# A change to a kernel

A Trainium2 kernel in Tile. Each change is traced through the code before it is run; then its result is given, and at the end why.

## The inputs

From the reference program:

~~~python
D_MODEL = 1024
BATCH = 1
SEQ = 2048
DEPTH = 1
CTX_LEN = 256
GRID_W = 64
D_MIX = D_MODEL
D_S5 = D_MIX // 2
D_HY = D_MIX - D_S5
S5_GROUP = 16
S5_GROUPS = D_S5 // S5_GROUP
S5_STATE = 64
S5_DT_MIN = 1e-3
S5_DT_MAX = 1e-1
HY_ORDER = 2
HY_BANDS = 16
HY_EMB = 1 + 2 * HY_BANDS
HY_FILTER_HIDDEN = 64
HY_DECAY_TARGET = 1e-2
HY_FAST_DECAY = 0.3
HY_SLOW_DECAY = 1.5
SHORT_CONV = 3
D_FF = 4 * D_MODEL
N_MOD = 6
POS_BASE = 10000.0
EPS = 1e-6
kernel_name = "hymba_s5_hyena_prefix_dit_block"
_first_inputs = setup_inputs
_narrow_inputs = setup_inputs
~~~

The reference program's inputs, by name, type and shape:

~~~text
x: float32 [1, 2048, 1024]
c: float32 [1, 1024]
ctx: float32 [1, 256, 1024]
c_ctx: float32 [1024]
ada_w: float32 [1, 1024, 6144]
ada_b: float32 [1, 6144]
norm1_g: float32 [1, 1024]
w_in: float32 [1, 1024, 2048]
s5_a_re: float32 [1, 2, 32, 64]
s5_a_im: float32 [1, 2, 32, 64]
s5_log_step: float32 [1, 2, 32]
s5_b_re: float32 [1, 2, 32, 64, 16]
s5_b_im: float32 [1, 2, 32, 64, 16]
s5_c_re: float32 [1, 2, 32, 16, 64]
s5_c_im: float32 [1, 2, 32, 16, 64]
s5_d: float32 [1, 512]
s5_glu_w: float32 [1, 512, 1024]
s5_glu_b: float32 [1, 1024]
hy_conv_w: float32 [1, 3, 1536]
hy_conv_b: float32 [1, 1536]
hy_f_w1: float32 [1, 33, 64]
hy_f_b1: float32 [1, 64]
hy_f_w2: float32 [1, 64, 64]
hy_f_b2: float32 [1, 64]
hy_f_freq: float32 [1, 64]
hy_f_w3: float32 [1, 64, 2048]
hy_decay: float32 [1, 2, 512]
hy_bias: float32 [1, 2, 512]
mix_g_s5: float32 [1, 512]
mix_g_hy: float32 [1, 512]
w_out: float32 [1, 1024, 1024]
norm2_g: float32 [1, 1024]
mlp_w1: float32 [1, 1024, 4096]
mlp_w2: float32 [1, 4096, 1024]
final_g: float32 [1024]
~~~

## The kernel

This version passes the check below. Parts that the changes do not touch are left out, as marked.

~~~python
import math
from contextlib import ExitStack
import numpy as np
import concourse.bass as bass
import concourse.tile as tile
from concourse import mybir
F32 = mybir.dt.float32
F32R = mybir.dt.float32r
I32 = mybir.dt.int32
AF = mybir.ActivationFunctionType
ALU = mybir.AluOpType
ADD, SUB, MUL, MAX, MIN = ALU.add, ALU.subtract, ALU.mult, ALU.max, ALU.min
SEQ, D, CTX, DFF = 2048, 1024, 256, 4096
NT = 16
HP = 0
ZP = -2000
ZSH = 0.8
HSH = 1.0
S5S = 0.85
WM = 1
FP = 0
FSH = 1.0
NS = 50
XB = 2
VB = 2
ASH = 0.9
OWP = 0
S5P = 0
AP = -2000
POOL_GP = 2
SWS = 0.8
SWP = 0
CWB = 2
MAGIC = 12582912.0
# ... lines 35 to 39 left out
PI_CLAMP = 3.1415925
TWO_PI = 2 * PI_CLAMP
def _tables():
# ... lines 43 to 47 left out
    def enc(p):
        ang = (p[:, None].astype(f) * omega[None, :]).astype(np.float64)
        return np.concatenate([np.sin(ang), np.cos(ang)], axis=-1).astype(f)
    c["posrow"] = np.tile(enc(np.arange(32)), (4, 1))
# ... lines 52 to 67 left out
    N = 4096
    k1 = np.arange(32)
    def st1(n1v, kk):
        th = 2 * np.pi * ((n1v * kk) % 64) / 64
        return np.cos(th), -np.sin(th)
    def rows(n1v):
        o = np.zeros((2, 32))
        for kk in k1:
            re, im = st1(n1v, kk)
            o[0, kk] = re
            o[1, kk] = im if kk else st1(n1v, 32)[0]
        return o
# ... lines 80 to 85 left out
    d1 = np.zeros((2, 2, 2, 32, 2, 2, 32))
# ... lines 87 to 136 left out
    return c
def dap(t, off, dims):
    return bass.AP(tensor=t.tensor, offset=t.offset + off, ap=dims)
class Build:
    def __init__(self, nc, tc, es, I, out, dbg=None, stop=None):
        self.nc, self.tc, self.es, self.I, self.out = nc, tc, es, I, out
        self.dbg = dbg or {}
        self.stop = stop
        self.const = es.enter_context(tc.tile_pool(name="const", bufs=1))
        self.dram = es.enter_context(tc.tile_pool(name="dram", bufs=1, space=bass.MemoryType.DRAM))
    def banks(self, name, **tags):
        assert sum(tags.values()) <= 8
        pool = self.tc.tile_pool(name=name, bufs=1, space=bass.MemoryType.PSUM, reuse_waits="tile")
        self.tags = tags
        return pool
    def ps(self, tag, cols=512):
        return self.psum.tile([128, 512], F32, tag=tag, name=tag, bufs=self.tags[tag])[:, 0:cols]
    def load(self, out, in_):
        self.nc.sync.dma_start(out=out, in_=in_)
    def split(self, h, l, src, leng=None):
        nc = self.nc
        nc.scalar.copy(out=h, in_=src)
        (leng or nc.gpsimd).tensor_tensor(out=l, in0=src, in1=h.bitcast(F32), op=SUB)
    def mm3(self, out, ah, al, bh, bl, start, stop):
        mm = self.nc.tensor.matmul
        mm(out=out, lhsT=ah, rhs=bh, start=start, stop=False)
        mm(out=out, lhsT=ah, rhs=bl, start=False, stop=False)
        mm(out=out, lhsT=al, rhs=bh, start=False, stop=stop)
    def token_rows(self, t, jj):
        return dap(t, jj * D, [[16 * D, 4], [64 * D, 32], [1, D]])
    def columns(self, pool, rows):
        nc, n = self.nc, sum(c for _, c in rows)
        R = pool.tile([n, 128], F32, name="R")
        r = 0
        for nm, c in rows:
            self.load(R[r:r + c, :], dap(self.I[nm], 0, [[128, c], [1, 128]]))
            r += c
        return R
    def turned(self, R, n):
        nc = self.nc
        p = self.ps("tr")
        nc.tensor.transpose(p[:, 0:n], R, self.ident[0:n, 0:n])
        col = self.const.tile([128, n], F32, name="col")
        nc.vector.tensor_copy(out=col, in_=p[:, 0:n])
        return col
    def setup(self):
        nc, I, const = self.nc, self.I, self.const
        R = self.columns(const, [("c", 8), ("c_ctx", 8)])
        self.ident = const.tile([128, 128], F32, name="ident")
        self.load(self.ident, I["ident"])
        th = const.tile([16, 128], F32, name="th")
        nc.scalar.activation(out=th, in_=R, func=AF.Tanh, scale=0.5)
        nc.vector.scalar_tensor_tensor(out=th, in0=th, scalar=1.0, in1=R, op0=ADD, op1=MUL)
        nc.vector.tensor_scalar(out=th, in0=th, scalar1=0.5, scalar2=None, op0=MUL)
        p = self.ps("tr")
        nc.tensor.transpose(p[:, 0:16], th, self.ident[0:16, 0:16])
        self.cc = const.tile([128, 8, 2], F32, name="cc")
        nc.vector.tensor_copy(out=self.cc.rearrange("p k v -> p v k"),
                              in_=p[:, 0:16].rearrange("p (v k) -> p v k", v=2))
    def setup_rest(self):
        nc, I, const = self.nc, self.I, self.const
        self.ones = const.tile([128, 128], F32, name="ones")
        nc.vector.memset(self.ones, 1.0)
        self.mhalf = const.tile([128, 1], F32, name="mhalf")
        nc.vector.memset(self.mhalf, -0.5)
        R = self.columns(const, [("norm1_g", 8), ("norm2_g", 8), ("mix_g_s5", 4), ("mix_g_hy", 4), ("s5_glu_b", 8),
                                 ("ada_b", 48)])
        self.col = self.turned(R, 80)
    def setup_last(self):
        I, const = self.I, self.const
        self.posrow = const.tile([128, 512], F32, name="posrow")
        self.load(self.posrow, I["posrow"])
        self.s1 = const.tile([128, 2, 128], F32, name="s1")
        self.load(self.s1, I["s1"])
        self.fin = const.tile([128, 2, 128], F32, name="fin")
        self.load(self.fin, I["fin"])
    def ada_first(self, pool):
        nc, I = self.nc, self.I
        mod = self.const.tile([128, 2, 16], F32, name="mod1")
        self.gs1 = self.const.tile([128, 2, 8], F32, name="gs1")
        for hf in range(2):
            hs = slice(8 * hf, 8 * hf + 8)
            pp = [self.ps("u") for _ in range(2)]
            for k in range(8):
                t = pool.tile([128, 1024], F32, tag="ada", name="ada", bufs=3)
                self.load(t, I["ada_w"][0, k * 128:(k + 1) * 128, 1024 * hf:1024 * hf + 1024])
                for n in range(2):
                    nc.tensor.matmul(out=pp[n][0:2], lhsT=self.cc[:, k, :], rhs=t[:, n * 512:n * 512 + 512],
                                     start=(k == 0), stop=(k == 7))
            row = pool.tile([2, 1024], F32, tag="row", name="row", bufs=1)
            for n in range(2):
                nc.scalar.copy(out=row[:, n * 512:n * 512 + 512], in_=pp[n][0:2])
            p = self.ps("tr")
            for m in range(8):
                nc.tensor.transpose(p[:, 2 * m:2 * m + 2], row[:, m * 128:m * 128 + 128], self.ident[0:2, 0:2])
            for v in range(2):
                nc.vector.tensor_tensor(out=mod[:, v, hs], in0=p[:, v:16:2], in1=self.col[:, 32 + 8 * hf:40 + 8 * hf],
                                        op=ADD)
                if hf:
                    nc.vector.scalar_tensor_tensor(out=self.gs1[:, v], in0=mod[:, v, hs], scalar=1.0,
                                                   in1=self.col[:, 0:8], op0=ADD, op1=MUL)
        self.shift1 = mod[:, :, 0:8]
    def ada_rest(self, pool):
        nc, I = self.nc, self.I
        self.SGATE = self.dram.tile([2, 1024], F32, name="SGATE")
        mod = self.const.tile([128, 16], F32, name="mod2")
        for blk in range(4):
            acc = pool.tile([128, 1024], F32, tag="aacc", name="aacc", bufs=1)
            for k in range(8):
                t = pool.tile([128, 1024], F32, tag="ada", name="ada", bufs=2)
                self.load(t, I["ada_w"][0, k * 128:(k + 1) * 128, 1024 * (blk + 2):1024 * (blk + 3)])
                if k == 0:
                    nc.vector.tensor_scalar(out=acc, in0=t, scalar1=self.cc[:, k, 0:1], scalar2=None, op0=MUL)
                else:
                    nc.vector.scalar_tensor_tensor(out=acc, in0=t, scalar=self.cc[:, k, 0:1], in1=acc,
                                                   op0=MUL, op1=ADD)
                yield
            if blk in (0, 3):
                row = pool.tile([1, 1024], F32, tag="ada", name="grow", bufs=2)
                self.load(row, dap(I["ada_b"], 1024 * (blk + 2), [[1024, 1], [1, 1024]]))
                for n in range(2):
                    ns = slice(n * 512, n * 512 + 512)
                    p = self.ps("s5")
                    nc.tensor.matmul(out=p[0:1], lhsT=self.ones[:, 0:1], rhs=acc[:, ns], start=True, stop=True)
                    nc.vector.tensor_tensor(out=row[:, ns], in0=p[0:1], in1=row[:, ns], op=ADD)
                self.load(self.SGATE[blk // 3:blk // 3 + 1], row)
            else:
                o = 8 * (blk - 1)
                p = self.ps("s5")
                for m in range(8):
                    nc.tensor.matmul(out=p[:, m:m + 1], lhsT=acc[:, m * 128:128 + m * 128],
                                     rhs=self.ones[:, 0:1], start=True, stop=True)
                nc.vector.tensor_tensor(out=mod[:, o:o + 8], in0=p[:, 0:8], in1=self.col[:, 56 + o:64 + o], op=ADD)
        self.shift2 = mod[:, 0:8]
        self.gs2 = self.const.tile([128, 8], F32, name="gs2")
        nc.vector.scalar_tensor_tensor(out=self.gs2, in0=mod[:, 8:16], scalar=1.0, in1=self.col[:, 8:16],
                                       op0=ADD, op1=MUL)
    def gates(self):
        self.gate1, self.gate2 = [self.late.tile([128, 1024], F32, name=f"gate{i}") for i in range(2)]
        for i, g in enumerate((self.gate1, self.gate2)):
            self.load(g, dap(self.SGATE, 1024 * i, [[0, 128], [1, 1024]]))
    def sin_reduced(self, pool, out_list, psum, bt, ft):
        nc = self.nc
        x = pool.tile([128, 512], F32, tag="f", name="sx", bufs=3)
        k = pool.tile([128, 512], F32, tag="fk", name="sk", bufs=1)
        nc.scalar.activation(out=x, in_=psum, func=AF.Identity, scale=ft, bias=bt)
        nc.vector.tensor_scalar(out=k, in0=x, scalar1=MAGIC, scalar2=None, op0=ADD)
        nc.vector.scalar_tensor_tensor(out=x, in0=k, scalar=MAGIC, in1=x, op0=SUB, op1=SUB)
        for dst, sl, view in out_list:
            nc.scalar.activation(out=dst, in_=view(x[sl]), func=AF.Sin, scale=-TWO_PI)
    def filters(self, pool):
        nc, I = self.nc, self.I
        w1 = pool.tile([66, 128], F32, name="w1")
        w2 = pool.tile([128, 128], F32, name="w2")
# ... lines 291 to 294 left out
        R = pool.tile([3, 2, 64], F32, name="v3")
# ... lines 296 to 298 left out
        for blk in range(4):
            emb = pool.tile([66, 512], F32, tag=("fe", "win")[blk // 3], name="emb", bufs=3 - blk // 3)
# ... lines 301 to 305 left out
        vt = pool.tile([128, 3], F32, name="vt")
        nc.vector.tensor_scalar(out=vt[:, 0:1], in0=v3[:, 0:1], scalar1=1.0 / (2 * math.pi), scalar2=None, op0=MUL)
        nc.vector.tensor_scalar(out=vt[:, 1:3], in0=v3[:, 1:3], scalar1=vt[:, 0:1], scalar2=None, op0=MUL)
        hb = pool.tile([128, 32, 128], F32, name="hb")
        nc.gpsimd.memset(hb[0:64, :, 64:128], 0.0)
        nc.gpsimd.memset(hb[64:128, :, 0:64], 0.0)
        for blk in range(4):
            if blk:
                self.load(embs[blk], I["emb"][:, blk * 512:blk * 512 + 512])
            p = self.ps("sn")
            nc.tensor.matmul(out=p, lhsT=w1, rhs=embs[blk], start=True, stop=True)
            h1 = pool.tile([128, 512], F32, tag="win", name="h1", bufs=2)
            self.sin_reduced(pool, [(h1, slice(0, 128), lambda a: a)], p, vt[:, 1:2], vt[:, 0:1])
            p = self.ps("sn")
            nc.tensor.matmul(out=p, lhsT=w2, rhs=h1, start=True, stop=True)
            vw = lambda a: a.rearrange("p (q m) -> p q m", m=64)
            self.sin_reduced(pool, [(hb[0:64, blk * 8:blk * 8 + 8, 0:64], slice(0, 64), vw),
                                    (hb[64:128, blk * 8:blk * 8 + 8, 64:128], slice(64, 128), vw)],
                             p, vt[:, 2:3], vt[:, 0:1])
            if blk == 0:
                nc.vector.memset(hb[64:128, 0, 64:65], 0.0)
        w3 = pool.tile([128, 2, 512], F32, name="w3")
        for d in range(2):
            self.load(w3[64 * d:64 * d + 64], dap(I["hy_f_w3"], d * 512, [[2048, 64], [1024, 2], [1, 512]]))
        dec = pool.tile([128, 2, 512], F32, name="dec")
        self.load(dec, dap(I["hy_decay"], 0, [[0, 128], [512, 2], [1, 512]]))
        nc.vector.scalar_tensor_tensor(out=dec.rearrange("p a b -> p (a b)"), in0=dec.rearrange("p a b -> p (a b)"),
                                       scalar=-1.0, in1=dec.rearrange("p a b -> p (a b)"), op0=MUL, op1=MAX)
        tneg = pool.tile([128, 32], F32, name="tneg")
        self.load(tneg, I["tneg"])
        d1 = pool.tile([128, 2, 128], F32, name="d1")
        self.load(d1, I["d1"])
        yield
        self.SF = []
        for o in range(2):
            SF = self.dram.tile([4, 32, 32, 512], F32, name=f"SF{o}")
            self.SF.append(SF)
            SFw = SF.rearrange("a k q c -> (a k) q c")
            for q in range(32):
                p = self.ps(("f1", "sn")[q % 2])
                nc.tensor.matmul(out=p, lhsT=hb[:, q, :], rhs=w3[:, o, :], start=True, stop=True)
                win = pool.tile([128, 512], F32, tag="win", name="win", bufs=2)
                nc.scalar.activation(out=win, in_=dec[:, o, :], func=AF.Exp, scale=tneg[:, q:q + 1])
                f = pool.tile([128, 512], F32, tag="f", name="f", bufs=3)
                nc.vector.tensor_tensor(out=f, in0=p, in1=win, op=MUL)
                if q == 0:
                    brow = pool.tile([1, 512], F32, tag="fk", name="brow", bufs=1)
                    self.load(brow, dap(I["hy_bias"], 512 * o, [[512, 1], [1, 512]]))
                    nc.vector.tensor_tensor(out=f[0:1, :], in0=f[0:1, :], in1=brow, op=ADD)
                p2 = self.ps(("f2", "u")[q % 2 if 32 * o + q < NS else 0])
                nc.tensor.matmul(out=p2, lhsT=d1[:, 0 if q == 0 else 1, :], rhs=f, start=True, stop=True)
                e = pool.tile([128, 512], F32, tag="fe", name="fe", bufs=3)
                nc.scalar.copy(out=e, in_=p2)
                self.load(SFw[:, q, :], e)
                yield
    def rstd(self, pool, ssq, n):
        nc = self.nc
        r = pool.tile([128, 1], F32, tag="rstd", name="rstd")
        nc.vector.tensor_scalar(out=r, in0=ssq, scalar1=1.0 / n, scalar2=1e-6, op0=MUL, op1=ADD)
        nc.gpsimd.tensor_tensor(out=r, in0=r, in1=self.mhalf, op=ALU.pow)
        return r
    def h_tile(self, pool, jj):
        nc = self.nc
        xt = pool.tile([128, 1024], F32, tag="xt", name="xt", bufs=self.xbufs)
        self.load(xt, self.token_rows(self.I["x"], jj))
        pc = pool.tile([128, 512], F32, tag="pc", name="pc")
        self.load(pc, dap(self.I["poscol"], jj * 512, [[16 * 512, 4], [0, 32], [1, 512]]))
        nc.gpsimd.tensor_tensor(out=xt[:, 0:512], in0=xt[:, 0:512], in1=self.posrow, op=ADD)
        nc.gpsimd.tensor_tensor(out=xt[:, 512:1024], in0=xt[:, 512:1024], in1=pc, op=ADD)
        return xt
    def normT(self, pool, xt, gs, sh, xs=None):
        nc = self.nc
        v = pool.tile([128, 8, 128], F32, tag="v", name="v", bufs=self.vbufs)
        ss = pool.tile([128, 1], F32, tag="ssq", name="ssq")
# ... lines 380 to 393 left out
    def proj_buffers(self):
        dram = self.dram
        self.SHN = dram.tile([NT, 128, 8, 128], F32, name="SHN")
        self.SG = [dram.tile([NT, 128, 512], F32, name=f"SG{o}") for o in range(2)]
        self.SA = [dram.tile([4, 32, 32, 512], F32, name=f"SA{o}") for o in range(2)]
        self.SU = dram.tile([512, 8, 288], F32, name="SU")
        self.SHALO = dram.tile([6, 128, 512], F32, name="SHALO")
        self.zrow = self.I["zrow"]
    def wblock(self, pool, blk, rpool):
        nc = self.nc
        hs, ls = [], []
        for k in range(8):
            raw = rpool.tile([128, 512], F32, tag="raw", name="raw", bufs=2)
            self.load(raw, self.I["w_in"][0, k * 128:k * 128 + 128, blk * 512:blk * 512 + 512])
            h = pool.tile([128, 512], F32R, tag="wh", name="wh", bufs=8)
            l = pool.tile([128, 512], F32R, tag="wl", name="wl", bufs=8)
            self.split(h, l, raw, leng=(nc.gpsimd, nc.vector)[k % 2])
            hs.append(h)
            ls.append(l)
        return hs, ls
    def cwblock(self, pool, blk):
        cw = pool.tile([128, 4, 512], F32, tag="cw", name="cw", bufs=CWB)
        self.load(cw[:, 0:3, :], dap(self.I["hy_conv_w"], blk * 512, [[0, 128], [1536, 3], [1, 512]]))
        self.load(cw[:, 3, :], dap(self.I["hy_conv_b"], blk * 512, [[0, 128], [1, 512]]))
        return cw
    def newHT(self, pool, n, bufs=2):
        return [pool.tile([128, 8, n], F32R, tag="hth", name="hth", bufs=bufs),
                pool.tile([128, 8, n], F32R, tag="htl", name="htl", bufs=bufs)]
    def splitHT(self, HT, c, v):
        sl = slice(c * 128, c * 128 + 128)
        for e, ks in ((self.nc.vector, slice(0, 4)), (self.nc.gpsimd, slice(4, 8))):
            self.split(HT[0][:, ks, sl], HT[1][:, ks, sl], v[:, ks], leng=e)
    def u_pass(self, pool, WU):
        nc, I = self.nc, self.I
        def proj(W, HT, m):
            p = self.ps("u", 256)
            sl = slice(m * 128, m * 128 + 128)
            for k in range(8):
                self.mm3(p, W[0][k][:, sl], W[1][k][:, sl], HT[0][:, k, :], HT[1][:, k, :], k == 0, k == 7)
            return p
        def umm(HT, dst):
            for m in range(4):
                p = proj(WU, HT, m)
                e = pool.tile([128, 256], F32, tag="ue", name="ue")
                nc.scalar.copy(out=e, in_=p)
                dst(m, e)
        def prep1(g):
            HT = self.newHT(pool, 256)
            for c in range(2):
                jj = 2 * g + c
                xt = self.h_tile(pool, jj)
                v = self.normT(pool, xt, self.gs1[:, 0], self.shift1[:, 0])
                self.load(self.SHN[jj], v)
                self.splitHT(HT, c, v)
            return HT
        def prepc():
            HT = self.newHT(pool, 256)
            for s in range(2):
                xt = pool.tile([128, 1024], F32, tag="xt", name="xt", bufs=self.xbufs)
                self.load(xt, dap(I["ctx"], s * 4 * D, [[D, 4], [8 * D, 32], [1, D]]))
                v = self.normT(pool, xt, self.gs1[:, 1], self.shift1[:, 1])
                self.splitHT(HT, s, v)
            return HT
        nxt = prep1(0)
        for g in range(8):
            HT = nxt
            nxt = prep1(g + 1) if g < 7 else prepc()
            h, j = divmod(2 * g, 8)
            def store(m, e):
                self.load(self.SU[m * 128:m * 128 + 128, j:j + 2, 32 + 128 * h:160 + 128 * h],
                          e.rearrange("p (j t) -> p j t", j=2))
# ... lines 465 to 467 left out
    def z_pass(self, pool, blks):
# ... lines 469 to 471 left out
        def finish(blk, jj, m2):
            s = st[blk].pop(("s", jj))
            o = pool.tile([128, 512], F32, tag="zo", name="zo", bufs=1)
            nc.vector.tensor_tensor(out=o, in0=s, in1=m2, op=ADD)
            if blk == 0:
                self.stage1(pool, o, jj, self.SA[0], ("pk", "pu"))
            else:
                self.load(self.SG[blk - 1][jj], o)
        def zconv(blk, jj, p):
            d = st[blk]
            m = []
            for i in range(3):
                late = i == 2 and jj == NT - 1
                t = pool.tile([128, 512], F32, tag="m2l" if late else f"m{i}", name=f"m{i}",
# ... lines 486 to 490 left out
            s = pool.tile([128, 512], F32, tag="s15" if last else "s", name="s", bufs=1 if last else 2)
# ... lines 492 to 508 left out
        def halo(blk, i, m):
            self.load(self.SHALO[2 * blk + i], m)
            sh = pool.tile([128, 512], F32, tag=f"sh{i}", name="sh", bufs=1)
            if i == 0:
                self.load(sh[32:128], self.SHALO[2 * blk, 0:96])
                self.load(sh[1:32], self.SHALO[2 * blk, 96:127])
                self.load(sh[0:1], self.zrow)
            else:
                self.load(sh[0:96], self.SHALO[2 * blk + 1, 32:128])
                self.load(sh[96:127], self.SHALO[2 * blk + 1, 1:32])
                self.load(sh[127:128], self.zrow)
            return sh
        def prep(jj):
            HT = self.newHT(pool, 128)
            v = pool.tile([128, 8, 128], F32, tag="v", name="v", bufs=1)
            self.load(v, self.SHN[jj])
            self.splitHT(HT, 0, v)
            return HT
        steps = [(blk, jj) for blk, _ in blks for jj in [NT - 1] + list(range(NT - 1))]
        makers = dict(blks)
        HT = prep(NT - 1)
        for i, (blk, jj) in enumerate(steps):
            if blk not in cw:
                cw[blk] = self.cwblock(pool, blk)
                W = makers[blk]()
# ... lines 534 to 539 left out
    def stage1(self, pool, u, jj, SA, tags):
        nc = self.nc
        SAw = SA.rearrange("a k q c -> (a k) q c")
        for b in range(2):
            p = self.ps(tags[b])
            nc.tensor.matmul(out=p, lhsT=self.s1[:, b, :], rhs=u, start=True, stop=True)
            e = pool.tile([128, 512], F32, tag="be", name="s1e", bufs=3)
            nc.scalar.copy(out=e, in_=p)
            self.load(SAw[:, 16 * b + jj, :], e)
    def conv_spectral(self, pool, o):
        nc, I = self.nc, self.I
        SB = self.dram.tile([4, 32, 32, 512], F32, name=f"SB{o}")
        SBw = SB.rearrange("a q k c -> (a q) k c")
        for k1 in range(32):
            fg = pool.tile([128, 256], F32, tag="fg", name="fg", bufs=3)
            self.load(fg, I["fg"][k1])
            a = pool.tile([128, 512], F32, tag="af", name="af", bufs=3)
            self.load(a, self.SF[o][:, k1])
            u = pool.tile([128, 512], F32, tag="au", name="au", bufs=3)
# ... lines 559 to 564 left out
            ka = pool.tile([128, 512], F32, tag="ka", name="ka")
            kb = pool.tile([128, 512], F32, tag="kb", name="kb")
# ... lines 567 to 574 left out
            m1 = pool.tile([128, 512], F32, tag="m1", name="m1")
            m2 = pool.tile([128, 512], F32, tag="m2", name="m2")
# ... lines 577 to 582 left out
            e = pool.tile([128, 512], F32, tag="be", name="be", bufs=3)
# ... lines 584 to 587 left out
    def conv_final(self, pool, o, jj):
        nc = self.nc
        p = self.ps(("pk", "z" if self.wide else "pk")[jj % 2])
        for b in range(2):
            t = pool.tile([128, 512], F32, tag="af", name="bq", bufs=3)
            self.load(t, self.SB[:, 16 * b + jj])
            nc.tensor.matmul(out=p, lhsT=self.fin[:, b, :], rhs=t, start=(b == 0), stop=(b == 1))
        g = pool.tile([128, 512], F32, tag="au", name="gx", bufs=3)
        self.load(g, self.SG[o][jj])
        z = pool.tile([128, 512], F32, tag="m1", name="zz")
        nc.vector.tensor_tensor(out=z, in0=p, in1=g, op=MUL)
        return z
    def exp_parts(self, pool, x, tag):
        nc = self.nc
        shp = [x.shape[0], x.shape[1]]
        k = pool.tile(shp, F32, name=tag + "k")
        q = pool.tile(shp, F32, name=tag + "q")
        ki = pool.tile(shp, I32, name=tag + "i")
# ... lines 606 to 615 left out
    def s5_params(self, pool, tmp):
        nc, I = self.nc, self.I
        TT, STT, TS = nc.vector.tensor_tensor, nc.vector.scalar_tensor_tensor, nc.vector.tensor_scalar
        T64 = lambda nm: tmp.tile([64, 64], F32, name=nm)
        ar, ai, ls = T64("ar"), T64("ai"), tmp.tile([64, 1], F32, name="ls")
# ... lines 621 to 624 left out
        step = tmp.tile([64, 1], F32, name="step")
# ... lines 626 to 630 left out
        E, EM = T64("E"), T64("EM")
# ... lines 632 to 640 left out
        sn, sh, cm = T64("sn"), T64("shalf"), T64("cm")
# ... lines 642 to 644 left out
        PR = tmp.tile([64, 20, 64], F32, tag="PR", name="PR", bufs=1)
        PI = tmp.tile([64, 20, 64], F32, tag="PI", name="PI", bufs=1)
# ... lines 647 to 666 left out
        tb = tmp.tile([64, 4, 64], F32, name="tb")
        def cmul(o, a, b, n):
            u = tb[:, 0:n, :]
            br = PR[:, b:b + 1, :].to_broadcast([64, n, 64])
            bi = PI[:, b:b + 1, :].to_broadcast([64, n, 64])
            xr, xi, yr, yi = PR[:, a:a + n], PI[:, a:a + n], PR[:, o:o + n], PI[:, o:o + n]
            TT(out=yr, in0=xr, in1=br, op=MUL)
            TT(out=u, in0=xi, in1=bi, op=MUL)
            TT(out=yr, in0=yr, in1=u, op=SUB)
            TT(out=yi, in0=xr, in1=bi, op=MUL)
            TT(out=u, in0=xi, in1=br, op=MUL)
            TT(out=yi, in0=yi, in1=u, op=ADD)
# ... lines 679 to 686 left out
        def trans(P2, idxs):
            p = self.ps("s5")
            for i, ix in enumerate(idxs):
                nc.tensor.transpose(p[:, i * 64:i * 64 + 64], P2[:, ix].rearrange("a b c -> a (b c)"),
                                    self.ident[0:64, 0:64])
            return p
        self.pw = {n: pool.tile([128, 9, 64], F32, name="pw" + n) for n in ("s1", "s2", "c1", "c2")}
# ... lines 694 to 697 left out
        self.lamr = self.const.tile([128, 12, 32], F32, name="lamr")
        self.lami = self.const.tile([128, 12, 2, 32], F32, name="lami")
        fD = [tmp.tile([128, 64], F32, name=f"fD{v}") for v in range(2)]
        for v in range(2):
            P2 = tmp.tile([64, 20, 2, 64], F32, tag="big", name="P2", bufs=1)
# ... lines 703 to 722 left out
        for v, nm in enumerate(("s5_b_re", "s5_b_im")):
            raw = tmp.tile([64, 64, 16], F32, tag="craw", name="braw", bufs=1)
            self.load(raw, dap(I[nm], 0, [[1024, 64], [16, 64], [1, 16]]))
            dup = tmp.tile([64, 16, 2, 64], F32, tag="big", name="bdup", bufs=1)
            for d in range(2):
                nc.gpsimd.tensor_copy(out=dup[:, :, d, :], in_=raw.rearrange("g p c -> g c p"))
            b = tmp.tile([128, 64, 16], F32, tag="P" + "RI"[v], name="bD", bufs=1)
# ... lines 730 to 737 left out
        self.bb = [pool.tile([128, 64, 16], F32, name=f"bb{v}") for v in range(2)]
        t2 = tmp.tile([128, 64, 16], F32, tag="craw", name="t2", bufs=1)
# ... lines 740 to 747 left out
        for v, nm in enumerate(("s5_c_re", "s5_c_im")):
            raw = tmp.tile([128, 8, 2, 64], F32, tag="craw", name="craw", bufs=1)
            for d in range(2):
                self.load(raw[:, :, d, :], dap(I[nm], 0, [[64, 128], [8192, 8], [1, 64]]))
            cD = pool.tile([128, 64, 16], F32, name=f"cD{v}")
# ... lines 753 to 759 left out
        self.SY = self.dram.tile([32, 8, 16, 256], F32, name="SY")
        self.SPW = self.dram.tile([4, 128, 9 * 64], F32, name="SPW")
        self.SBC = self.dram.tile([4, 128, 64 * 16], F32, name="SBC")
# ... lines 763 to 766 left out
    def s5_weights(self, pool):
        nc = self.nc
        TT = nc.vector.tensor_tensor
        self.pw = {n: pool.tile([128, 9, 64], F32, name="pw" + n, bufs=1) for n in ("s1", "s2", "c1", "c2")}
        for i, n in enumerate(("s1", "s2", "c1", "c2")):
            self.load(self.pw[n].rearrange("p a b -> p (a b)"), self.SPW[i])
        bc = [pool.tile([128, 64, 16], F32, name=f"bc{i}", bufs=1) for i in range(4)]
# ... lines 774 to 776 left out
        dcol = pool.tile([16, 32], F32, name="dcol", bufs=1)
        self.load(dcol, dap(self.I["s5_d"], 0, [[1, 16], [16, 32]]))
        dg = pool.tile([16, 32, 16], F32, name="dg", bufs=1)
        TT(out=dg, in0=self.ident[0:16, 0:16].unsqueeze(1).to_broadcast([16, 32, 16]),
           in1=dcol.unsqueeze(2).to_broadcast([16, 32, 16]), op=MUL)
        self.SWI = self.dram.tile([128, 2, 32, 128], F32, name="SWI")
        self.SCL = self.dram.tile([128, 2, 32, 144], F32, name="SCL")
        self.STZ = self.dram.tile([128, 32, 128], F32, name="STZ")
        for q in range(8):
            gq = slice(4 * q, 4 * q + 4)
            wts, cls = [], []
            for d in range(2):
                gs = slice(32 * d + 4 * q, 32 * d + 4 * q + 4)
                def pw(n, hi, rev):
                    a = self.pw[n][:, 0:hi, gs]
                    a = a[:, ::-1, :] if rev else a
                    return a.rearrange("p t g -> p g t").unsqueeze(3).to_broadcast([128, 4, hi, 16])
                def cv(a, n):
                    return a[:, gs, :].unsqueeze(2).to_broadcast([128, 4, n, 16])
                t = pool.tile([128, 4, 9, 16], F32, tag="clt", name="clt", bufs=1)
                cl = pool.tile([128, 4, 9, 16], F32, tag="cl", name="cl", bufs=3)
# ... lines 798 to 801 left out
                wt = pool.tile([128, 4, 8, 16], F32, tag="wt", name="wt", bufs=3)
                t = pool.tile([128, 4, 8, 16], F32, tag="wtt", name="wtt", bufs=1)
# ... lines 804 to 810 left out
                wi = pool.tile([128, 512], F32, tag="wi", name="wi")
# ... lines 812 to 815 left out
            KM = pool.tile([16, 4, 15, 16], F32, tag="KM", name="KM", bufs=1)
# ... lines 817 to 830 left out
    def s5_in(self, pool, part, NG):
        nc = self.nc
        g0, NP = NG * part, NG // 2
        WI = pool.tile([128, 2, NG, 128], F32, tag="WI", name="WI", bufs=1)
        U = pool.tile([128, NG, 288], F32, tag="U", name="U")
# ... lines 836 to 839 left out
        X = [pool.tile([128, 2, NP, 288], F32, tag=f"X{d}", name=f"X{d}", bufs=2) for d in range(2)]
# ... lines 841 to 851 left out
    def s5_scan(self, pool, part, NG, d, eng, g0, n_g, X, SR):
        nc, TT = self.nc, eng.tensor_tensor
        NP = NG // 2
# ... lines 855 to 858 left out
        tt = [pool.tile([128, 2, n_g, 32], F32, tag=f"tt{tg}{i}", name="tt", bufs=1) for i in range(2)]
        def cmac(o, ix, n, x, add):
            t = [a[:, :, :, 0:n] for a in tt]
            L0 = self.lamr[:, ix, lc].unsqueeze(1).unsqueeze(3).to_broadcast([128, 2, n_g, n])
            L1 = self.lami[:, ix, :, lc].unsqueeze(3).to_broadcast([128, 2, n_g, n])
            TT(out=t[0], in0=L0, in1=x, op=MUL)
            TT(out=t[1], in0=L1, in1=x[:, ::-1], op=MUL)
            TT(out=t[0], in0=t[0], in1=t[1], op=ADD)
            TT(out=o, in0=add, in1=t[0], op=ADD)
        def xs(a, n=32):
            return X[:, :, gs, a:a + n]
        def slot(m):
            return xs(32 + (m % 2) * 128 + (m // 2) * 32)
# ... lines 872 to 879 left out
        E = pool.tile([128, 2, n_g, 32], F32, tag=f"E{tg}", name="E", bufs=1)
# ... lines 881 to 899 left out
    def s5_part(self, pool, part, after, NG):
        nc = self.nc
        g0, NP = NG * part, NG // 2
        U, X = self.s5_live.pop(part)
        CL = pool.tile([128, 2, NG, 144], F32, tag="CL", name="CL", bufs=1)
        TZ = pool.tile([128, NG, 128], F32, tag="TZ", name="TZ", bufs=1)
# ... lines 906 to 908 left out
        S = [pool.tile([128, NP, 2, 256], F32, tag="WS", name="SR", bufs=2) for d in range(2)]
# ... lines 910 to 918 left out
        for gq in range(NG // 4):
            Y = pool.tile([128, 4, 256], F32, tag="Y", name="Y", bufs=1)
# ... lines 921 to 931 left out
    def s5(self, pool, NG=4):
        self.s5_live = {}
        parts = 32 // NG
        yield from self.s5_in(pool, 0, NG)
        for q in range(parts):
            self.pool_gp = POOL_GP * NG // 8
            yield from self.s5_part(pool, q, self.s5_in(pool, q + 1, NG) if q < parts - 1 else iter(()), NG)
    def glu(self, pool):
        nc, I = self.nc, self.I
        self.SM = self.dram.tile([4, 128, 8, 2, 128], F32, name="SM")
        wh = pool.tile([128, 4, 1024], F32R, name="gwh", bufs=1)
        wl = pool.tile([128, 4, 1024], F32R, name="gwl", bufs=1)
        for k in range(4):
            raw = pool.tile([128, 1024], F32, tag="graw", name="graw")
            self.load(raw, I["s5_glu_w"][0, k * 128:k * 128 + 128, :])
            self.split(wh[:, k], wl[:, k], raw)
        self.rs5 = self.const.tile([128, NT], F32, name="rs5")
        def norm(blk, total):
            pr = self.ps("sy")
            for b in range(2):
                nc.tensor.matmul(out=pr[:, b:b + 1], lhsT=total[:, b * 128:b * 128 + 128],
                                 rhs=self.ones[:, 0:1], start=True, stop=True)
            r = pool.tile([128, 2], F32, tag="grs", name="grs")
            nc.vector.tensor_scalar(out=r, in0=pr[:, 0:2], scalar1=1.0 / 512, scalar2=1e-6, op0=MUL, op1=ADD)
            nc.gpsimd.tensor_tensor(out=self.rs5[:, 2 * blk:2 * blk + 2], in0=r,
                                    in1=self.mhalf.to_broadcast([128, 2]), op=ALU.pow)
        for blk in range(8):
            y = pool.tile([128, 4, 256], F32, tag="gy", name="gy")
            for k in range(4):
                self.load(y[:, k], self.SY[8 * k:8 * k + 8, blk])
            yh = pool.tile([128, 4, 256], F32R, tag="gyh", name="gyh")
            yl = pool.tile([128, 4, 256], F32R, tag="gyl", name="gyl")
            for k in range(4):
                self.split(yh[:, k], yl[:, k], y[:, k])
            for m in range(4):
# ... lines 967 to 973 left out
                sg = pool.tile([128, 256], F32, tag="gsg", name="gsg")
                nc.scalar.activation(out=sg, in_=pp[0], func=AF.Sigmoid, bias=self.col[:, 28 + m:29 + m])
                s = pool.tile([128, 256], F32, tag="gs", name="gs")
# ... lines 977 to 979 left out
                sq = pool.tile([128, 256], F32, tag="gsq" if m else "gsum", name="gsq")
# ... lines 981 to 990 left out
    def out_weights(self, pool, rpool, W):
        nc = self.nc
        W[0] = pool.tile([128, 8, 1024], F32R, name="owh")
        W[1] = pool.tile([128, 8, 1024], F32R, name="owl")
        for k in range(8):
            raw = rpool.tile([128, 1024], F32, tag="graw", name="oraw")
            self.load(raw, self.I["w_out"][0, k * 128:k * 128 + 128, :])
            nc.vector.scalar_tensor_tensor(out=raw, in0=raw, scalar=self.col[:, 16 + k:17 + k], in1=self.gate1,
                                           op0=MUL, op1=MUL)
            self.split(W[0][:, k], W[1][:, k], raw)
            yield
    def out_tile(self, pool, W, jj, y, SH1, HN):
# ... lines 1003 to 1005 left out
        s = pool.tile([128, 4, 128], F32, tag="os", name="os", bufs=1)
        self.load(s, self.SM[:, :, i, h, :].rearrange("m c p -> c m p"))
        sh = pool.tile([128, 4, 128], F32R, tag="osh", name="osh")
        sl = pool.tile([128, 4, 128], F32R, tag="osl", name="osl")
        self.split(sh, sl, s)
        yh = pool.tile([128, 4, 128], F32R, tag="oyh", name="oyh")
        yl = pool.tile([128, 4, 128], F32R, tag="oyl", name="oyl")
        ss = pool.tile([128, 1], F32, tag="oss", name="oss")
        nc.scalar.activation(out=pool.tile([128, 512], F32, tag="oyq", name="oyq", bufs=1), in_=y, func=AF.Square, accum_out=ss)
# ... lines 1015 to 1019 left out
        xt = self.h_tile(pool, jj)
# ... lines 1021 to 1032 left out
        v = self.normT(pool, xt, self.gs2, self.shift2, pool.tile([128, 1024], F32, tag="hs", name="hs", bufs=1))
        HN(jj, v)
    def mlp_half(self, pool, rpool, hn, acc, jjs, fill):
        nc, I = self.nc, self.I
        FC = 256
        def w1_load(fc):
            wh = pool.tile([128, 8, FC], F32R, tag="w1h", name="w1h", bufs=1)
            wl = pool.tile([128, 8, FC], F32R, tag="w1l", name="w1l", bufs=1)
            for q in range(2):
                raw = rpool.tile([128, 4, FC], F32, tag="wraw", name="w1r", bufs=2)
                self.load(raw, dap(I["mlp_w1"], q * 512 * DFF + fc * FC, [[DFF, 128], [128 * DFF, 4], [1, FC]]))
                self.split(wh[:, 4 * q:4 * q + 4], wl[:, 4 * q:4 * q + 4], raw)
            return wh, wl
        def w2_load(fc):
            wh = pool.tile([128, 2, 1024], F32R, tag="w2h", name="w2h", bufs=1)
            wl = pool.tile([128, 2, 1024], F32R, tag="w2l", name="w2l", bufs=1)
            for m in range(2):
                raw = rpool.tile([128, 1024], F32, tag="wraw", name="w2r", bufs=2)
                self.load(raw, I["mlp_w2"][0, fc * FC + m * 128:fc * FC + m * 128 + 128, :])
                nc.vector.tensor_tensor(out=raw, in0=raw, in1=self.gate2, op=MUL)
                self.split(wh[:, m], wl[:, m], raw)
            return wh, wl
        def up(fc):
            wh, wl = w1_load(fc)
            hid = {}
            for tb in range(2):
                for m in range(2):
# ... lines 1060 to 1063 left out
                    r = pool.tile([128, 512], F32, tag="hr", name="hr")
                    nc.scalar.activation(out=r, in_=p, func=AF.Relu)
                    nc.vector.tensor_tensor(out=r, in0=p, in1=r, op=MUL)
                    h = pool.tile([128, 512], F32R, tag="hh", name="hh", bufs=6)
                    l = pool.tile([128, 512], F32R, tag="hl", name="hl", bufs=6)
# ... lines 1069 to 1071 left out
        def down(fc, hid):
            wh, wl = w2_load(fc)
            for t in range(8):
                tb, c = divmod(t, 4)
                cs = slice(c * 128, c * 128 + 128)
                for n in range(2):
                    ns = slice(n * 512, n * 512 + 512)
                    p = self.ps("dn")
                    for m in range(2):
                        h, l = hid[tb, m]
                        self.mm3(p, h[:, cs], l[:, cs], wh[:, m, ns], wl[:, m, ns], m == 0, m == 1)
                    nc.vector.tensor_tensor(out=acc[t][:, ns], in0=p, in1=acc[t][:, ns], op=ADD)
        nf = DFF // FC
        prev = up(0)
# ... lines 1086 to 1091 left out
        for t in range(8):
            o = pool.tile([128, 1024], F32, tag="of", name="of")
            ss = pool.tile([128, 1], F32, tag="fss", name="fss")
            nc.scalar.activation(out=o, in_=acc[t], func=AF.Square, accum_out=ss)
            r = self.rstd(pool, ss, D)
            nc.vector.scalar_tensor_tensor(out=o, in0=acc[t], scalar=r, in1=self.fing, op0=MUL, op1=MUL)
            self.load(self.token_rows(self.out, jjs[t]), o)
    def weave(self, *streams):
        streams = [st + (False, 0, 1.0)[len(st) - 2:] for st in streams]
        order = sorted(((i + 0.5) / st[1] * st[4], j) for j, st in enumerate(streams) for i in range(st[1]))
        tc = self.tc
        base = count = tc.cur_priority
        for _, j in order:
            start = tc.cur_priority = (count if WM else base) - streams[j][3]
            next(streams[j][0], None)
            count += tc.cur_priority - start
        tc.cur_priority = count if WM else base
        for st in streams:
            if st[2]:
                for _ in st[0]:
                    pass
    def run(self):
        nc, tc, I = self.nc, self.tc, self.I
        P = lambda nm, bufs=2, side="left": tc.tile_pool(name=nm, bufs=bufs, side=side, reuse_waits="tile")
        B = lambda nm, **t: self.banks(nm, **t)
# ... lines 1117 to 1120 left out
        with B("pE", tr=2, sn=1, f1=1, f2=1, u=2, s5=1) as self.psum:
            self.setup()
            with P("F", 1, side="right") as pf, P("AR", side="right") as par:
                fl = self.filters(pf)
                with P("A1") as pa, P("St", 1) as tmp, P("S", 1) as ps:
                    next(fl)
                    self.setup_rest()
                    self.ada_first(pa)
                    self.setup_last()
                    self.s5_params(ps, tmp)
                self.weave((fl, NS, 0), (self.ada_rest(par), 32, 1, AP, ASH))
                self.xbufs, self.vbufs = XB, VB
                with P("U") as pu:
                    WU = self.wblock(pw, 0, pw2)
                    self.weave((self.u_pass(pu, WU), 8, 1), (fl, 64 - NS, 1, FP, FSH))
        WV = self.wblock(pw2, 1, pw2)
        with ExitStack() as es:
# ... lines 1138 to 1148 left out
            self.SZ = self.dram.tile([NT, 128, 512], F32, name="SZ")
            def hyena():
                yield from self.conv_spectral(self.hy, 0)
                for jj in range(NT):
                    z = self.conv_final(self.hy, 0, jj)
                    self.stage1(self.hy, z, jj, self.SA[1], ("pu", "pu"))
                    yield
                self.wide = True
                yield from self.conv_spectral(self.hy, 1)
                for jj in range(NT):
                    z = self.conv_final(self.hy, 1, jj)
                    self.load(self.SZ[jj], z)
                    yield
# ... lines 1162 to 1171 left out
            with P("G") as pg:
                self.gates()
                W = {}
                self.weave((hg, 16, 1, HP), (self.glu(pg), 8, 1), (self.out_weights(ow, pg, W), 8, 1, OWP))
        self.fing = self.late.tile([128, 1024], F32, name="fing")
        self.load(self.fing, dap(I["final_g"], 0, [[0, 128], [1, 1024]]))
        with P("N", 1) as pn:
            SH1 = self.dram.tile([NT, 128, 1024], F32, name="SH1")
            SHN2 = self.dram.tile([2, 128, 4, 8, 128], F32, name="SHN2")
            def new_hn():
                return [[pn.tile([128, 8, 512], F32R, tag=f"hn{tb}{v}", name="hn") for v in range(2)]
                        for tb in range(2)]
            hn = new_hn()
            def HN(jj, v):
                tb, c = divmod(jj % 8, 4)
                cs = slice(c * 128, c * 128 + 128)
                if jj < 8:
                    self.split(hn[tb][0][:, :, cs], hn[tb][1][:, :, cs], v)
                else:
                    self.load(SHN2[tb, :, c], v)
            with B("pO", tr=2, pt=2, oa=2, ob=2) as self.psum, P("O") as po:
# ... lines 1193 to 1195 left out
                for jj in range(NT):
                    y = po.tile([128, 512], F32, tag="oy", name="oy")
# ... lines 1198 to 1200 left out
            with B("pM", up=4, dn=4) as self.psum, P("M") as pm:
                for hf in range(2):
                    acc = [pm.tile([128, 1024], F32, tag=f"acc{t}", name="acc", bufs=1) for t in range(8)]
                    if hf == 0:
                        for tag, n in (("hr", 2), ("hh", 6), ("hl", 6)):
                            pm.tile([128, 512], F32 if tag == "hr" else F32R, tag=tag, name=tag, bufs=n)
                    else:
                        hn = new_hn()
                        for tb in range(2):
                            for c in range(4):
                                v = pm.tile([128, 8, 128], F32, tag="vr", name="vr", bufs=1)
# ... lines 1212 to 1214 left out
                    def fill():
                        for t in range(8):
                            self.load(acc[t], SH1[8 * hf + t])
                    self.mlp_half(pm, mp, hn, acc, list(range(8 * hf, 8 * hf + 8)), fill)
_INS = ['x', 'c', 'ctx', 'c_ctx', 'ada_w', 'ada_b', 'norm1_g', 'w_in',
# ... lines 1220 to 1224 left out
def kernel(**inputs):
# ... lines 1226 to 1230 left out
    for name, a in given:
        arrays[f"in_{name}"] = a
        args[name] = nc.dram_tensor(f"in_{name}", a.shape, mybir.dt.from_np(a.dtype), kind="ExternalInput").ap()
    out = nc.dram_tensor("out_0", (1, SEQ, D), F32, kind="ExternalOutput").ap()
    with tile.TileContext(nc, schedule_with_timeline_sim=True) as tc, ExitStack() as es:
        Build(nc, tc, es, args, out).run()
    r = run_bass_kernel_spmd(nc, [arrays], core_ids=[0])
    return r.results[0]["out_0"]
~~~

## The check

Each version is built for the chip and then run in the instruction-level simulator with its race detector on. The run must end, and the outputs must be finite and agree with the reference within bounds. A version can fail by a data race, a semaphore race, a deadlock, NaN or inf, wrong values, a read of memory that it has not written, or a refusal by the build. The simulator fills memory that was never written with NaN and refuses most reads of bytes that still belong to an earlier tile. Tile gives a tile its slot at its first write; tiles of one tag take their slots in the order in which the code first writes them, while other ready work may be reordered; a deadlock over slots is found when the kernel is built.

## Change 1, to the kernel above

~~~diff
--- before.py
+++ after.py
@@ -21,6 +21,9 @@
 FP = 0
 FSH = 1.0
 NS = 50
+ADB = 2
+F2 = 1
+FLB = 2
 XB = 2
 VB = 2
 ASH = 0.9
@@ -218,12 +221,12 @@
             hs = slice(8 * hf, 8 * hf + 8)
             pp = [self.ps("u") for _ in range(2)]
             for k in range(8):
-                t = pool.tile([128, 1024], F32, tag="ada", name="ada", bufs=3)
+                t = pool.tile([128, 1024], F32, tag="ada", name="ada", bufs=ADB)
                 self.load(t, I["ada_w"][0, k * 128:(k + 1) * 128, 1024 * hf:1024 * hf + 1024])
                 for n in range(2):
                     nc.tensor.matmul(out=pp[n][0:2], lhsT=self.cc[:, k, :], rhs=t[:, n * 512:n * 512 + 512],
                                      start=(k == 0), stop=(k == 7))
-            row = pool.tile([2, 1024], F32, tag="row", name="row", bufs=1)
+            row = pool.tile([2, 1024], F32, tag="aacc", name="row", bufs=1)
             for n in range(2):
                 nc.scalar.copy(out=row[:, n * 512:n * 512 + 512], in_=pp[n][0:2])
             p = self.ps("tr")
@@ -243,7 +246,7 @@
         for blk in range(4):
             acc = pool.tile([128, 1024], F32, tag="aacc", name="aacc", bufs=1)
             for k in range(8):
-                t = pool.tile([128, 1024], F32, tag="ada", name="ada", bufs=2)
+                t = pool.tile([128, 1024], F32, tag="ada", name="ada", bufs=ADB)
                 self.load(t, I["ada_w"][0, k * 128:(k + 1) * 128, 1024 * (blk + 2):1024 * (blk + 3)])
                 if k == 0:
                     nc.vector.tensor_scalar(out=acc, in0=t, scalar1=self.cc[:, k, 0:1], scalar2=None, op0=MUL)
@@ -252,7 +255,7 @@
                                                    op0=MUL, op1=ADD)
                 yield
             if blk in (0, 3):
-                row = pool.tile([1, 1024], F32, tag="ada", name="grow", bufs=2)
+                row = pool.tile([1, 1024], F32, tag="ada", name="grow", bufs=ADB)
                 self.load(row, dap(I["ada_b"], 1024 * (blk + 2), [[1024, 1], [1, 1024]]))
                 for n in range(2):
                     ns = slice(n * 512, n * 512 + 512)
@@ -324,26 +327,32 @@
                              p, vt[:, 2:3], vt[:, 0:1])
             if blk == 0:
                 nc.vector.memset(hb[64:128, 0, 64:65], 0.0)
-        w3 = pool.tile([128, 2, 512], F32, name="w3")
-        for d in range(2):
-            self.load(w3[64 * d:64 * d + 64], dap(I["hy_f_w3"], d * 512, [[2048, 64], [1024, 2], [1, 512]]))
         dec = pool.tile([128, 2, 512], F32, name="dec")
         self.load(dec, dap(I["hy_decay"], 0, [[0, 128], [512, 2], [1, 512]]))
         nc.vector.scalar_tensor_tensor(out=dec.rearrange("p a b -> p (a b)"), in0=dec.rearrange("p a b -> p (a b)"),
                                        scalar=-1.0, in1=dec.rearrange("p a b -> p (a b)"), op0=MUL, op1=MAX)
         tneg = pool.tile([128, 32], F32, name="tneg")
         self.load(tneg, I["tneg"])
-        d1 = pool.tile([128, 2, 128], F32, name="d1")
+        d1 = pool.tile([128, 2, 128], F32, tag="fk", name="d1")
         self.load(d1, I["d1"])
+        w3h, w3l = [pool.tile([128, 2, 512], F32R, name=f"w3{i}") for i in range(2)]
+        for o in range(2):
+            w3 = pool.tile([128, 512], F32, tag="f", name="w3", bufs=3)
+            for d in range(2):
+                self.load(w3[64 * d:64 * d + 64], dap(I["hy_f_w3"], 1024 * o + 512 * d, [[2048, 64], [1, 512]]))
+            self.split(w3h[:, o], w3l[:, o], w3)
+        d1h, d1l = [pool.tile([128, 2, 128], F32R, name=f"d1{i}") for i in range(2)]
+        self.split(d1h, d1l, d1)
         yield
-        self.SF = []
-        for o in range(2):
-            SF = self.dram.tile([4, 32, 32, 512], F32, name=f"SF{o}")
-            self.SF.append(SF)
-            SFw = SF.rearrange("a k q c -> (a k) q c")
-            for q in range(32):
-                p = self.ps(("f1", "sn")[q % 2])
-                nc.tensor.matmul(out=p, lhsT=hb[:, q, :], rhs=w3[:, o, :], start=True, stop=True)
+        self.SF = [self.dram.tile([4, 32, 32, 512], F32, name=f"SF{o}") for o in range(2)]
+        SFw = [SF.rearrange("a k q c -> (a k) q c") for SF in self.SF]
+        for q in range(32):
+            hh = pool.tile([128, 128], F32R, tag="hbh", name="hbh", bufs=2)
+            hl = pool.tile([128, 128], F32R, tag="hbl", name="hbl", bufs=2)
+            self.split(hh, hl, hb[:, q, :])
+            for o in range(2):
+                p = self.ps(("f1", "sn")[o])
+                self.mm3(p, hh, hl, w3h[:, o, :], w3l[:, o, :], True, True)
                 win = pool.tile([128, 512], F32, tag="win", name="win", bufs=2)
                 nc.scalar.activation(out=win, in_=dec[:, o, :], func=AF.Exp, scale=tneg[:, q:q + 1])
                 f = pool.tile([128, 512], F32, tag="f", name="f", bufs=3)
@@ -352,11 +361,18 @@
                     brow = pool.tile([1, 512], F32, tag="fk", name="brow", bufs=1)
                     self.load(brow, dap(I["hy_bias"], 512 * o, [[512, 1], [1, 512]]))
                     nc.vector.tensor_tensor(out=f[0:1, :], in0=f[0:1, :], in1=brow, op=ADD)
-                p2 = self.ps(("f2", "u")[q % 2 if 32 * o + q < NS else 0])
-                nc.tensor.matmul(out=p2, lhsT=d1[:, 0 if q == 0 else 1, :], rhs=f, start=True, stop=True)
+                p2 = self.ps(("f2", "u")[o if 2 * q + o < NS else 0])
+                v = 0 if q == 0 else 1
+                if F2:
+                    fh = pool.tile([128, 512], F32R, tag="fh", name="fh", bufs=2)
+                    fl = pool.tile([128, 512], F32R, tag="fl", name="fl", bufs=FLB)
+                    self.split(fh, fl, f)
+                    self.mm3(p2, d1h[:, v], d1l[:, v], fh, fl, True, True)
+                else:
+                    nc.tensor.matmul(out=p2, lhsT=d1[:, v, :], rhs=f, start=True, stop=True)
                 e = pool.tile([128, 512], F32, tag="fe", name="fe", bufs=3)
                 nc.scalar.copy(out=e, in_=p2)
-                self.load(SFw[:, q, :], e)
+                self.load(SFw[o][:, q, :], e)
                 yield
     def rstd(self, pool, ssq, n):
         nc = self.nc
@@ -1090,9 +1106,9 @@
             prev = cur
         down(nf - 1, prev)
         for t in range(8):
-            o = pool.tile([128, 1024], F32, tag="of", name="of")
+            o = pool.tile([128, 1024], F32, tag="of", name="of", bufs=3)
             ss = pool.tile([128, 1], F32, tag="fss", name="fss")
-            nc.scalar.activation(out=o, in_=acc[t], func=AF.Square, accum_out=ss)
+            nc.scalar.activation(out=pool.tile([128, 1024], F32, tag="fsq", name="fsq", bufs=1), in_=acc[t], func=AF.Square, accum_out=ss)
             r = self.rstd(pool, ss, D)
             nc.vector.scalar_tensor_tensor(out=o, in0=acc[t], scalar=r, in1=self.fing, op0=MUL, op1=MUL)
             self.load(self.token_rows(self.out, jjs[t]), o)
@@ -1122,10 +1138,10 @@
             self.setup()
             with P("F", 1, side="right") as pf, P("AR", side="right") as par:
                 fl = self.filters(pf)
-                with P("A1") as pa, P("St", 1) as tmp, P("S", 1) as ps:
+                with P("St", 1) as tmp, P("S", 1) as ps:
                     next(fl)
                     self.setup_rest()
-                    self.ada_first(pa)
+                    self.ada_first(par)
                     self.setup_last()
                     self.s5_params(ps, tmp)
                 self.weave((fl, NS, 0), (self.ada_rest(par), 32, 1, AP, ASH))
@@ -1236,3 +1252,4 @@
         Build(nc, tc, es, args, out).run()
     r = run_bass_kernel_spmd(nc, [arrays], core_ids=[0])
     return r.results[0]["out_0"]
+TLS=True
~~~

### Trace

1. The diff, hunk by hunk.
 - Constants `ADB = 2`, `F2 = 1`, `FLB = 2`, and `TLS=True` at the end of the file.
 - `ada_first`: tag `ada` goes from 3 to 2 buffers; `row` [2,1024] moves to tag `aacc`, bufs 1.
 - `ada_rest`: `ada` buffers are spelled `ADB`, still 2.
 - `filters`, set-up: whole `w3` becomes two [128,512] tiles on tag `f`; `d1` moves to tag `fk`; F32R pairs `w3h/w3l` and `d1h/d1l` are new.
 - `filters`, main loop: `q` outer, `o` inner; `hbh/hbl` and `fh/fl` pairs; `mm3` instead of fp32 matmuls; banks chosen by `o`.
 - `mlp_half` tail: `of` gets 3 buffers; new `fsq`, 1 buffer.
 - `run`: pool `A1` is gone and `ada_first` takes `par`.

2. `ada` in `par`. `ada_first` makes 16 tiles over 2 slots, then `ada_rest` makes 32 plus two `grow` tiles. Trip k=2 of hf=0 waits for both matmuls of k=0, which need only `self.cc` and the `u` banks. Shapes are at most 4096 B per partition. Could priority `AP = -2000` pull `ada_rest` ahead? First writes on one tag keep code order, so it cannot take a slot early.

3. `aacc`, one slot. Order: row hf=0, row hf=1, acc blk=0..3. Row hf=0 is released after eight transposes into `tr`; row hf=1 is written later. Does a cycle arise with `ada`? At `ada_rest` blk 0, t(k=0) holds an `ada` slot and waits for `acc`, whose slot waits for row hf=1's transposes. Those need `ident`, `pp` and a `tr` bank, not an `ada` slot. Between blocks, `grow` precedes the next block's t in code, and acc blk 0's matmuls need nothing from the next block. Closed.

4. `par` is open over both users: the `with P("F"...), P("AR"...)` block surrounds `ada_first(par)` and the weave. No printed line still names `pa` there.

5. Tag `fk`, one slot: eight `sk` tiles, then `d1`, then `brow` for o=0 and o=1 at q=0. `d1` [128,2,128] is 1024 B in a 2048 B slot. Its only readers are the two instructions of `self.split(d1h, d1l, d1)`, before the first `yield`. Afterwards the matmul uses `d1h[:, v], d1l[:, v]`; only the dead `else` branch names `d1`. So `brow` overwrites nothing live, and `brow` o=1 waits for the add of o=0.

6. Tag `f`, three slots: `sx` tiles, two `w3` tiles, then 64 `f` tiles. Old source: offset 512d, dims [2048,64],[1024,2],[1,512], so order o lies at 1024o+512d. New offset `1024 * o + 512 * d` with [2048,64],[1,512]: the same elements. Partitions 0..63 and 64..127 are both loaded before the split reads 128.

7. Split operands. `nc.scalar.copy` rounds into F32R; `nc.gpsimd.tensor_tensor` subtracts from SBUF inputs `w3`, `d1`, `hb[:, q, :]` and `f`. All are SBUF, so the ban on GpSimd with PSUM is not touched. `f` is first made by VectorE from `in0=p`. `hb` has all 128 columns written: live halves by Sin, the others by `memset`, and `hb[64:128, 0, 64:65]` again by the vector memset.

8. `mm3(..., True, True)`: flags are start=True/stop=False, False/False, False/True. One group of three matmuls goes to one bank; output is 512 fp32 columns, exactly 2 KiB. The PSUM page of the Trainium skill says a first matmul with the clear flag resets the bits, and later ones accumulate; no other group opens in that bank, because the tag holds one live tile per slot. Sum = hh·wh + hh·wl + hl·wh; only the product of the two residues is dropped, as in the projections. Values stay finite and close.

9. Banks and loop order. Trip 0: q=0,o=0 uses `f1`, `f2`. Trip 1: q=0,o=1 uses `sn`, `u`. Trip 49: q=24,o=1 has 2q+o=49<50, so `u`. Trip 50: q=25,o=0 uses `f2`; trips 51..63 use `f2` only. The first weave does `NS`=50 resumes, trips 0..49, so `u` is not taken by filters during `u_pass`. Remaining: 14 = 64−50. Trip 63 writes `SFw[1][:, 31, :]`. All 64 (o,q) rows are written.

10. Does `fl` in `filters` collide with the generator `fl` in `run`? It is a local of the generator; `run` keeps its own name. `o` is rebound by the set-up loop and then by the inner loop, harmlessly. `self.SF` is now filled after the first `yield`, hence at the first weave step, and its printed reader `conv_spectral` runs after the generator is drained.

11. `fh/fl`, two slots each: a `fh` slot waits for the `mm3` two trips back, which needs `f2` or `u`, freed by the `e` copy. `fe` has three slots freed by the store. No consumer waits on a later allocation. `hbh/hbl` serve both `o` trips of a q. Closed.

12. Space in pool `F`. Removed: 4096+1024 = 5120. Added: 8192+2048+2048+8192 = 20480. Net +15360 B. `A1` had 3·4096+4096 = 16384 B, so the `St`/`S` phase shrinks by 1024 B. In the `U` phase `A1` was already closed. `U`: HT pairs 32768, `ue` 2048, `xt` 8192, `pc` 4096, `v` 8192, together 55296 plus small ones. `S` is 9216+8192+8192 = 25600; `St` shows 10240 (PR, PI)+10240 (`big`)+4096+1024+512+1792 = 27904 plus `exp_parts` and other temporaries. These are 53504 plus 1024 of slack plus those temporaries (several 256 B tiles), so the `U` phase is about level with a phase that fitted. `normT` is left out in part; a full total cannot be formed.

13. Space in pool `M`, in bytes: acc 32768, hr 4096, hh and hl 24576, vr 4096, w1 pair 16384, w2 pair 16384, `of` 12288, `fsq` 4096: 114688. `pn` 65536, `wraw` 8192, gates and `fing` 12288: 200704. `const`: R, ident, th, ones 2048; cc 64; mhalf 4; col 320; mod1/gs1 192; posrow 2048; s1 and fin 2048; mod2/gs2 96; lamr 1536; lami 3072; rs5 64: 11492. Sum 212196, plus small `fss`/`rstd` slots. The SBUF page of the Trainium skill gives about 208 KiB usable. It fits by roughly 0.6 KiB, though `run` hides some pool openings.

14. The tail itself. ACT writes `fsq` and `ss`; `o` is now written only by the vector op and then stored. `fsq` is never read, so nothing reads unwritten bytes; its single slot serializes ACT writes. `o` rotates over three slots, with t=3 waiting for the store of t=0. Values are unchanged.

15. Weighing. No order, value or coverage fault was found. The riskiest new access is `d1` sharing `fk` with `brow`, closed by `self.split(d1h, d1l, d1)` before the loop. What remains is space: pool `M` near the limit and the `U` phase with unseen parts; both printed sums fit. The forecast is a pass, with a refusal for space as the main alternative.

Verdict before the run: it passes the check (chance of passing: 80 in 100).

### Result

The version passed the check.

## Why change 1 passed

A near version deadlocked:

~~~text
DeadlockException: Deadlock detected!
Tile brow_706 (needed by I-707, InstDMACopy from kernel.py::158) is waiting for a slot of tag 'fk' of pool 'F' (bufs=1); all of that tag's slots are held by d1_209.
Tile sn_792 (needed by I-793, InstMatmult from kernel.py::165) is waiting for a slot of tag 'sn' (without tag= or offset=, a tile's tag is its name) of pool 'pE' (bufs=1); all of that tag's slots are held by sn_756.
Tile f_762 (needed by I-763, InstTensorTensor from kernel.py::359) is waiting for a slot of tag 'f' (without tag= or offset=, a tile's tag is its name) of pool 'F' (bufs=3); all of that tag's slots are held by f_704, f_726, f_749.
[cut]
~~~

From that version to this one:

~~~diff
--- before.py
+++ after.py
@@ -22,6 +22,6 @@
 FSH = 1.0
 NS = 50
-ADB = 3
-F2 = 0
+ADB = 2
+F2 = 1
 FLB = 2
 XB = 2
~~~

The place most likely to break is tag `fk`, one slot of pool `F`. The change puts `d1` there with `tag="fk"`, and `brow` needs the same slot at q=0. With `F2 = 1` the loop takes `self.mm3(p2, d1h[:, v], d1l[:, v], fh, fl, True, True)`. The last reads of `d1` are then in `self.split(d1h, d1l, d1)`, before the first `yield`, so its slot is free before `brow` is loaded.

In the near version `F2 = 0` takes `nc.tensor.matmul(out=p2, lhsT=d1[:, v, :], rhs=f, start=True, stop=True)`, which reads `d1` on all 64 trips. `brow_706` waits for the slot held by `d1_209`. The release of `d1` waits for those matmuls, and the first needs the `f` to which `brow` is added. The waits on `f_762` and `sn_792` are likely the back-up behind it: `f_704`, `f_726`, `f_749` fill the three `f` slots.

`ADB` also differs, but no `ada` tile is in the uncut part of the message. ADB=3 with `F2 = 1`: not run.

The deciding rule, that a tile keeps its slot until its last access and a one-slot tag waits for it, comes from the message and Tile's release rule. In the kernel before the change, `d1` had a slot of its own under its own name.

On a chip. No chip run of this version is shown, and a pass in the simulator leaves that open.

The trace in hindsight. The forecast was right. Step 5 decided it: `d1` is read only by the split, and the `else` branch is dead.

Step 13's fit holds, though its "roughly 0.6 KiB" is a little too large. Its sum of 212196 B against about 212,800 B leaves about 600 B. Tile pads an SBUF tile to 32 B per partition, so the two slots each of `fss` and `rstd` (if pool `M` has the default two buffers) and the padding of `mhalf` take 156 B more and leave just under 0.5 KiB.

Steps 12 and 13 rest partly on left-out lines of `normT`, `exp_parts`, `mlp_half` and `run`; step 12's "about level" is therefore an estimate. The build's success settles both space doubts. It also settles the `aacc` and `ada` slot doubts of steps 2 and 3 for the builder.

To carry over. When a change moves a long-lived tile onto a one-slot tag that a later tile also uses, find the last reader of the first tile under the constants actually set, since a branch inside the loop can keep the slot held past the later tile's first write.
